# A change to a kernel

A Trainium2 kernel in raw Bass. Each change is traced through the code before it is run; then its result is given, and at the end why.

## The inputs

From the reference program:

~~~python
D_MODEL = 1024
BATCH = 1
SEQ = 1024
DEPTH = 2
N_MIXERS = 2
EPS = 1e-6
ATTN_HEADS = 16
ATTN_KV_HEADS = 4
ATTN_HEAD_DIM = D_MODEL // ATTN_HEADS
ATTN_GROUP = ATTN_HEADS // ATTN_KV_HEADS
WINDOW = 128
BLOCK = 128
ROPE_THETA = 500000.0
ROPE_DIM = ATTN_HEAD_DIM // 4
Q_W = ATTN_HEADS * ATTN_HEAD_DIM
KV_W = ATTN_KV_HEADS * ATTN_HEAD_DIM
MEM_LEN = 256
MEM_HEADS = 4
MEM_HEAD_DIM = 128
MEM_W = MEM_HEADS * MEM_HEAD_DIM
LRU_WIDTH = D_MODEL
LRU_BLOCKS = 8
LRU_BLOCK_DIM = LRU_WIDTH // LRU_BLOCKS
LRU_C = 8.0
CONV_WIDTH = 4
CONV_LEFT = (CONV_WIDTH - 1) // 2
ATTN_IN_W = Q_W + 2 * KV_W + MEM_W
LRU_IN_W = 2 * LRU_WIDTH + MEM_W
MIX_OUT_W = Q_W + MEM_W
D_FF = 4 * D_MODEL
NEG = -1e30
DEPTH_2 = 1
CHUNK = 64
GLA_HEADS = 4
GLA_DK = D_MODEL // 2
GLA_DV = D_MODEL
GLA_HEAD_DK = GLA_DK // GLA_HEADS
GLA_HEAD_DV = GLA_DV // GLA_HEADS
GATE_RANK = 16
GATE_TAU = 16.0
POOL_WIDTH = D_MODEL
POOL_WINDOWS = (2, 4, 8, 16)
POOL_GROUPS = len(POOL_WINDOWS)
N_BRANCHES = 2
def setup_inputs(seed=0):
    out = dict(first_inputs(seed))
    for name, value in second_inputs(seed + 1).items():
        if name != "x":
            out[name + "_2"] = value
    return out
def setup_inputs(seed=0):
    import zlib
    import numpy as np
    out = dict(_drawn_inputs(seed))
    spreads = {}
    factors = {'mem_norm': 4.922, 'attn_sinks': 8.0, 'lru_ba': 28.822, 'lru_bx': 6.35}
    for name, (base, spread) in spreads.items():
        noise = np.random.default_rng([zlib.crc32(name.encode()), seed]).standard_normal(out[name].shape)
        drawn = base * np.exp(spread * noise) if base else spread * noise
        out[name] = __import__('jax').numpy.asarray(drawn.astype(out[name].dtype))
    for name, factor in factors.items():
        out[name] = (out[name] * factor).astype(out[name].dtype)
    return out
~~~

## The kernel

This version passes the check below. Parts that the changes do not touch are left out, as marked.

~~~python
from contextlib import ExitStack, contextmanager
import numpy as np
import concourse.bass as bass
from concourse import mybir
F32 = mybir.dt.float32
F32R = mybir.dt.float32r
I32 = mybir.dt.int32
ALU = mybir.AluOpType
ACT = mybir.ActivationFunctionType
AX_X = mybir.AxisListType.X
P = 128
D = 1024
S = 1024
KT = D // P
NBLK = S // P
MEM = 256
MEM_HEADS = 4
HEADS = 16
EARLY = 6
KV = 4
HD = 64
SINK_SCALE = HD ** -0.5
# ... lines 23 to 31 left out
RANK = 16
# ... lines 33 to 45 left out
START, BASE, PREV = {}, {}, {}
_n, _done, _before = 0, {"act": 0, "dve": 0}, None
for _name, _count, _eng in PHASES:
    START[_name], BASE[_name], PREV[_name] = _n, dict(_done), _before
# ... lines 50 to 56 left out
LATE = ("nmlp0", "nmix1", "nmlp1", "nfin")
# ... lines 58 to 61 left out
VCOLS, _at = {}, 0
# ... lines 63 to 65 left out
    VCOLS[_name] = _at
    _at += _n
N_VEC = _at
CCOLS, _at = {}, 0
for _name, _n in (("ident", 128), ("ones", 128), ("perm", 128), ("dup", 256), ("freq", 1), ("half", 2)):
    CCOLS[_name] = _at
    _at += _n
N_CONST = _at
class Chain:
    def __init__(self, eng, sem):
        self.eng, self.sem, self.turn, self.per, self.n = eng, sem, None, 0, 0
    def link(self, ins):
        ins.then_inc(self.sem, 1)
        self.n += 1
        self.eng.wait_ge(self.sem, self.n if self.turn is None else self.turn * self.per + self.n)
    @contextmanager
    def loop(self, count, per):
        first = self.n
        with self.eng.Fori(0, count) as i:
            self.turn, self.per = i, per
            yield i
            assert self.n == first + per, (self.n - first, per)
        self.turn, self.n = None, first + per * count
def build(nc, xT, memT, pos, wjobs, lru_w, alpha_w, alpha_up, pool_w, vec, const, masks, pair_masks, inv_count,
          ln_rows, scratch, gate_tiles, kv_tiles, out):
    with ExitStack() as ctx:
        base = (nc.sbuf_base + 31) // 32 * 32
        def sb(name, shape, dt, at):
            return nc.alloc_sbuf_tensor_at(name, shape, dt, offset=base + at)
        def sem(name):
            return ctx.enter_context(nc.semaphore(name))
        KB = 1024
        X_AT, H_AT, U_AT, W_AT, R_AT = 0, 32 * KB, 96 * KB, 160 * KB, 184 * KB
        X = sb("X", [P, KT, S], F32, X_AT)
        Hhi = sb("Hhi", [P, KT, S], F32R, H_AT)
        Hlo = sb("Hlo", [P, KT, S], F32R, H_AT + 32 * KB)
# ... lines 102 to 104 left out
        whi = sb("whi", [P, 2, KT, P], F32R, W_AT + 8 * KB)
        wlo = sb("wlo", [P, 2, KT, P], F32R, W_AT + 16 * KB)
        T = sb("T", [P, 2, S], F32, R_AT)
        MK = sb("MK", [P, MEM_HEADS, MEM], F32, R_AT + 8 * KB)
        MV = sb("MV", [P, 2, MEM_HEADS, P], F32, R_AT + 12 * KB)
        vecs = sb("vecs", [P, N_VEC], F32, R_AT + 16 * KB)
        cst = sb("cst", [P, N_CONST], F32, R_AT + 17 * KB)
        stat = sb("stat", [P, 48], F32, R_AT + 19 * KB + 640)
        O_sb = sb("O_sb", [P, 2, P], F32, R_AT + 19 * KB + 832)
        probsT = sb("probsT", [P, 2, 3 * P], F32, R_AT + 20 * KB + 832)
        squares = sb("squares", [P, 2, S], F32, H_AT + 48 * KB)
        acc = sb("acc", [P, S], F32, H_AT + 56 * KB)
        rstd = sb("rstd", [P, S], F32, H_AT + 60 * KB)
        acc_late = sb("acc_late", [P, S], F32, U_AT + 60 * KB)
        r2 = sb("r2", [P, S], F32, R_AT + 19 * KB + 832)
        squares_1 = sb("squares_1", [P, 2, S], F32, R_AT + 8 * KB)
# ... lines 121 to 126 stand in the diff
        mixed = sb("mixed", [P, KT, S], F32, U_AT + 32 * KB)
        mo = sb("mo", [P, MEM_HEADS, S], F32, X_AT)
        MOhi = sb("MOhi", [P, MEM_HEADS, S], F32R, U_AT)
        MOlo = sb("MOlo", [P, MEM_HEADS, S], F32R, U_AT + 16 * KB)
        keys = sb("keys", [P, KV, S + 2 * P], F32, U_AT)
        vals = sb("vals", [P, NBLK + 2, KV * HD], F32, U_AT + 20 * KB)
        cos = sb("cos", [P, S], F32, X_AT + 16 * KB)
        sin = sb("sin", [P, S], F32, X_AT + 20 * KB)
        wmask = sb("wmask", [P, 3, 3 * P], F32, X_AT + 24 * KB)
        probs = sb("probs", [P, 2, 3 * P], F32, X_AT + 29 * KB)
# ... lines 137 to 181 left out
        both = sb("both", [P, KT, S], F32, H_AT)
# ... lines 183 to 194 left out
        G = ctx.enter_context(nc.psum_tensor("G", [P, 2, S], F32))
        AUX = ctx.enter_context(nc.psum_tensor("AUX", [P, 4, 512], F32))
        ident = cst[:, CCOLS["ident"]:CCOLS["ident"] + P]
        ones = cst[:, CCOLS["ones"]:CCOLS["ones"] + P]
        perm = cst[:, CCOLS["perm"]:CCOLS["perm"] + P]
        freq = cst[:, CCOLS["freq"]:CCOLS["freq"] + 1]
        def vcol(name, i):
            return vecs[:, VCOLS[name] + i:VCOLS[name] + i + 1]
        def dcol(name, i, width=1):
            return vecs[:, bass.ds(VCOLS[name] + i, width)]
        w_loaded = [sem("w_loaded0"), sem("w_loaded1")]
        w_hi = sem("w_hi")
        w_split = sem("w_split")
        job_done = sem("job_done")
        evac = {"act": sem("evac_act"), "dve": sem("evac_dve")}
        act_chain, dve_chain, pool_chain = sem("act_chain"), sem("dve_chain"), sem("pool_chain")
        tables = sem("tables")
        x_loaded = sem("x_loaded")
        x_back = [sem("x_back0"), sem("x_back1")]
        x_saved = sem("x_saved")
        mem_in, mem_ready = sem("mem_in"), sem("mem_ready")
        kv_saved, kv_in = sem("kv_saved"), sem("kv_in")
        pos_in, masks_in, pads = sem("pos_in"), sem("masks_in"), sem("pads")
        out_done = sem("out_done")
        norm_s = {k: sem(f"norm_{k}") for k in ("sq", "acc", "ssq", "var", "r", "t", "hi", "lo")}
# ... lines 220 to 225 stand in the diff
        up_hi, up_lo, up_sq = [sem("up_hi0"), sem("up_hi1")], [sem("up_lo0"), sem("up_lo1")], [sem("up_sq0"), sem("up_sq1")]
        early_hi, early_lo = sem("early_hi"), sem("early_lo")
        lw_in = [sem("lw_in0"), sem("lw_in1")]
        l_dec, l_xc, l_mm, l_sig, l_exp, l_a2, l_e, l_sq, l_ix, l_h, l_sum, l_y = (
            sem("l_" + k) for k in ("dec", "xc", "mm", "sig", "exp", "a2", "e", "sq", "ix", "h", "sum", "y"))
        l_dx, l_de = sem("l_dx"), sem("l_de")
        g_in, g_low, g_lowc, g_z, g_abs, g_min, g_zero = (sem("g_" + k) for k in ("in", "low", "lowc", "z", "abs", "min", "zero"))
        g_diff, g_exp, g_dq, g_dk, g_w, g_keep = (sem("g_" + k) for k in ("diff", "exp", "dq", "dk", "w", "keep"))
        g_vt, g_vc, g_kt, g_kc, g_up, g_st, g_o, g_oc = (sem("g_" + k) for k in ("vt", "vc", "kt", "kc", "up", "st", "o", "oc"))
# ... lines 235 to 244 left out
        o_tr, o_xt, o_ev, o_st, o_ag, o_sd, o_rs, o_ce, o_y = (
            sem("o_" + k) for k in ("tr", "xt", "ev", "st", "ag", "sd", "rs", "ce", "y"))
# ... lines 247 to 254 left out
        def wait_apart(eng, semaphore, value):
            eng.wait_ge(semaphore, value)
            eng.sem_inc(stood[eng], 1)
        def scored(par, u, width):
            return G[:, par, 0:width] if u % 3 == 2 else AUX[:, u % 3, 0:width]
        block = ctx.enter_context(nc.Block())
        @block.sync
        def _(sp):
# ... lines 263 to 271 left out
            for c in range(4):
                cols = slice(c * 2 * P, (c + 1) * 2 * P)
# ... lines 274 to 357 left out
        def _(pe):
            def psum_waits(name, l, par, own=None, other=None):
                e = EVAC[name]
                pe.wait_ge(evac[e], l + (1 + (BASE[name][e] if own is None else 0)) if own is None else own + l + 1)
                if PREV[name] not in (None, e):
                    o = PREV[name]
                    pe.wait_ge(evac[o], (2 + BASE[name][o] if other is None else other + 2) - (par == 0))
            def job_part(q, n, par, hi, lo, ready, kt=KT, width=S):
                half = min(width, 512)
                halves = width // half
                k, c = q // halves, q % halves
                if q == 0:
                    pe.wait_ge(w_split, n + 1)
                if c == 0 and ready is not None:
                    pe.wait_ge(*(ready(k) if callable(ready) else (ready[0], ready[1] + (k + 1))))
                cols = slice(c * half, (c + 1) * half)
                for j, (w, x) in enumerate(((whi, hi), (whi, lo), (wlo, hi))):
                    mm = pe.matmul(G[:, par, cols], w[:, par, k, :], x[:, k, cols],
                                   start=(k == 0 and j == 0), stop=(k == kt - 1 and j == 2))
                if q == kt * halves - 1:
                    mm.then_inc(job_done, 1)
            def job(n, par, hi, lo, ready, kt=KT, width=S):
                for q in range(kt * (width // min(width, 512))):
                    job_part(q, n, par, hi, lo, ready, kt, width)
            def next_part(q, n, par, shift, ready=None, eng="act"):
                if q == 0:
                    pe.wait_ge(evac[eng], n + shift)
                job_part(q, n, par, Hhi, Hlo, ready)
            def jobs(name, count, hi, lo, ready, after=None, **kw):
                with pe.Fori(0, count // 2) as i:
                    for par in range(2):
                        psum_waits(name, i * 2 + par, par)
                        job(i * 2 + (START[name] + par), par, hi, lo, ready, **kw)
                        if after:
                            after(i, par)
# ... lines 393 to 400 left out
            def mem_jobs(l, half, ready=None):
                n0 = START[f"mem{l}"] + 4 * half
                with pe.Fori(0, 2) as i:
                    for par in range(2):
                        pe.wait_ge(evac["act"], i * 2 + (n0 + par + 1))
                        pe.wait_ge(w_loaded[par], i * 16 + (n0 // 2 + 1) * 16)
                        for t in range(1 + half):
                            for k in range(KT):
# ... lines 409 to 414 left out
                                else:
                                    mm = pe.matmul(G[:, par, 0:MEM], wraw[:, par, k, :], mraw[:, k, :], start=(k == 0),
                                                   stop=(k == KT - 1))
                        mm.then_inc(job_done, 1)
            def attention(s, i, par, subs, nk, kop, vop, between, probs=probs, probsT=probsT, O_sb=O_sb):
                U = NBLK * subs
                dim = P // subs
                def scores(u):
                    b, h = u // subs, u % subs
                    if u >= 3:
                        pe.wait_ge(s["pr"], i * U + (u - 2))
                    pe.matmul(scored(par, u, nk * P), T[:, h, b * P:(b + 1) * P], kop(b),
                              start=True, stop=True).then_inc(s["sc"], 1)
                def turn(u):
                    pe.wait_ge(s["pr"], i * U + (u + 1))
                    if u:
                        pe.wait_ge(s["pc"], i * U + u)
                    for t in range(nk):
                        tr = pe.transpose(AUX[:, 2, t * P:(t + 1) * P], probs[:, u % 2, t * P:(t + 1) * P], ident)
                    tr.then_inc(s["pt"], 1)
                def weigh(u):
                    b, h = u // subs, u % subs
                    pe.wait_ge(s["pc"], i * U + (u + 1))
                    if h == 0 and b:
                        pe.wait_ge(s["os"], i * NBLK + b)
                    for t in range(nk):
                        mm = pe.matmul(AUX[:, 3, h * dim:(h + 1) * dim], probsT[:, u % 2, t * P:(t + 1) * P],
                                       vop(b, t), start=(t == 0), stop=(t == nk - 1))
                    mm.then_inc(s["pv"], 1)
                def turn_result(b):
                    pe.wait_ge(s["os"], i * NBLK + (b + 1))
                    if b:
                        pe.wait_ge(s["oc"], i * NBLK + b)
                    pe.transpose(G[:, par, 512:512 + P], O_sb[:, b % 2, :], ident).then_inc(s["ot"], 1)
# ... lines 449 to 463 left out
            def mem_attention(l):
                s, name = attns["am"], f"mq{l}"
                e = EVAC[name]
                shift = 1 + BASE[name][e] - START[name]
# ... lines 468 to 470 left out
                else:
                    psum_waits(name, 0, 0)
                    job(START[name], 0, Hhi, Hlo, (norm_s["lo"], tiles_before(f"nmix{l}")))
                def head_of(i, par, last=False):
                    head = i * 2 + par
                    after = head + (START[name] + 1)
                    pe.wait_ge(evac[e], i * 2 + (3 + BASE[name][e] + par))
                    if l and head:
                        pe.wait_ge(s["oc"], (MEM_HEADS + head) * NBLK)
# ... lines 480 to 482 left out
                    def between(u):
                        if last:
                            for q in range(max(2 * u - 4, 0), max(2 * u - 2, 0)):
                                next_part(q, after, 1 - par, shift, (early_lo, EARLY * l), e)
                        else:
                            for q in range(2 + 2 * u, min(4 + 2 * u, 16)):
                                next_part(q, after, 1 - par, shift, eng=e)
                    attention(s, head + MEM_HEADS * l, par, 1, 2,
                              lambda b: MK[:, bass.ds(head, 1), :].rearrange("p a n -> p (a n)"),
                              lambda b, t: MV[:, t, bass.ds(head, 1), :].rearrange("p a n -> p (a n)"), between,
                              *((probs1, probsT1, O_sb1) if l else ()))
                if l:
                    for head in range(MEM_HEADS):
                        head_of(head // 2, head % 2, head == MEM_HEADS - 1)
                else:
# ... lines 498 to 574 stand in the diff
                def up(c, i):
                    for par in range(2):
                        pe.wait_ge(evac["act"], c * 8 + i * 2 + (a0 + par + 1))
                        pe.wait_ge(evac["dve"], c * 8 + (d0 + 2 - (par == 0)))
                        job(c * 16 + i * 2 + (n0 + par), par, Hhi, Hlo, (norm_s["lo"], tiles_before(f"nmlp{l}")))
                def down(c):
                    with pe.Fori(0, 4) as i:
                        for par in range(2):
                            pe.wait_ge(evac["dve"], c * 8 + i * 2 + (d0 + par + 1))
                            pe.wait_ge(evac["act"], c * 8 + (a0 + 8 + 2 - (par == 0)))
                            job(c * 16 + i * 2 + (n0 + 8 + par), par, Uhi, Ulo, (up_lo[l], c * 8))
# ... lines 586 to 594 left out
            def lru():
                shift = 1 + BASE["lru"]["dve"] - START["lru"]
                def gates(par, dr):
                    for g in range(2):
                        for c in range(2):
                            mm = pe.matmul(AUX[:, 2 * g + c, :], lw[:, par, 2 * dr + g, :], xc[par][:, c * 512:(c + 1) * 512],
                                           start=True, stop=True)
                    mm.then_inc(l_mm, 1)
                def block_of(j, i, par, ahead=True):
# ... lines 604 to 612 left out
                    else:
                        psum_waits("mq1", 0, 0)
# ... lines 615 to 617 left out
                psum_waits("lru", 0, 0)
# ... lines 619 to 625 left out
            def gla():
# ... lines 627 to 630 left out
                for k in range(KT):
                    for c in range(2):
                        mm = pe.matmul(AUX[0:RANK, 2 + c, :], alow_w[:, k, :], X[:, k, c * 512:(c + 1) * 512],
# ... lines 634 to 636 left out
                shift = 1 + a0 - START["gla"]
# ... lines 638 to 642 left out
                for h in range(KV):
                    for c in range(2):
# ... lines 645 to 647 left out
                        mm = pe.matmul(AUX[:, 2 * (h % 2) + c, :], aup_w[:, h * P:(h + 1) * P], alow[:, c * 512:(c + 1) * 512],
# ... lines 649 to 819 left out
        def _(act):
# ... lines 821 to 869 left out
            def empty(n, par, dst, width=S):
                wait_apart(act, job_done, n + 1)
                act.copy(dst, G[:, par, 0:width]).then_inc(evac["act"], 1)
# ... lines 873 to 907 left out
            def attention(s, i, par, subs, nk, dst, scale, sink=None, probs=probs, probsT=probsT):
                U = NBLK * subs
                def exp(u):
                    if u >= 2:
                        act.wait_ge(s["pt"], i * U + (u - 1))
                    if u >= 4:
                        act.wait_ge(s["os"], i * NBLK + ((u - 4) // subs + 1))
                    wait_apart(act, s["mx"], i * U + (u + 1))
                    t = u % 4
                    negm = stat[:, 4 + t:5 + t]
                    if sink:
                        act.activation(stat[:, 12 + t:13 + t], sink(u % subs), ACT.Exp, bias=negm)
                        src = probs[:, u % 2, :]
                    else:
                        src = scored(par, u, nk * P)
                    act.activation(probs[:, u % 2, 0:nk * P], src, ACT.Exp, bias=negm, scale=scale,
                                   accum_out=stat[:, 8 + t:9 + t]).then_inc(s["pr"], 1)
                def copies(u):
                    act.wait_ge(s["pt"], i * U + (u + 1))
                    if u >= 2:
                        act.wait_ge(s["pv"], i * U + (u - 1))
                    act.copy(probsT[:, u % 2, 0:nk * P], AUX[:, 2, 0:nk * P]).then_inc(s["pc"], 1)
                def result(b):
                    wait_apart(act, s["ot"], i * NBLK + (b + 1))
                    act.copy(dst(b), G[:, par, 512:512 + P]).then_inc(s["oc"], 1)
# ... lines 933 to 941 left out
                result(NBLK - 1)
            def mem_attention(l):
                name = f"mq{l}"
                if l:
                    act.wait_ge(l_y, 2 + 7)
                with act.Fori(0, 2) as i:
                    for par in range(2):
                        head = i * 2 + par
                        if l == 0:
                            empty(i * 2 + (START[name] + par), par, T[:, 0, :])
                        attention(attns["am"], head + MEM_HEADS * l, par, 1, 2,
# ... lines 953 to 979 stand in the diff
                act.wait_ge(attns["am"]["oc"], (l + 1) * MEM_HEADS * NBLK)
                for k in range(EARLY, KT):
                    act.copy(Hhi[:, k, :], mixed[:, k, :]).then_inc(split_hi[l], 1)
                for k in range(MEM_HEADS):
                    act.copy(MOhi[:, k, :], mo[:, k, :]).then_inc(split_hi[l], 1)
                act.wait_ge(split_lo[l], KT - EARLY + MEM_HEADS)
                act.dma_start(X[:], xT if l == 0 else scratch[0]).then_inc(x_back[l], 16)
            def mlp(l):
                name = f"nmlp{l}"
                r = NORMS.index(name)
                for k in range(KT):
                    act.wait_ge(evac["dve"], 3 + BASE[f"wo_mem{l}"]["dve"] + k)
# ... lines 992 to 998 left out
                def up(c, i):
                    for par in range(2):
                        act.wait_ge(job_done, c * 16 + i * 2 + (n0 + par + 1))
                        act.activation(T[:, par, :], G[:, par, :], ACT.Relu).then_inc(evac["act"], 1)
                        wait_apart(act, evac["act"], c * 8 + i * 2 + (3 + BASE[f"up{l}0"]["act"] + par))
# ... lines 1004 to 1008 left out
                act.activation(r2[:], sums(S), ACT.Sqrt, bias=eps_col, scale=1.0 / D).then_inc(norm_s["r"], 1)
# ... lines 1010 to 1014 left out
            def lru():
# ... lines 1016 to 1020 left out
                def high_of(n, i, par):
                    act.wait_ge(w_split, n)
# ... lines 1023 to 1232 left out
        def _(dve):
# ... lines 1234 to 1282 left out
            def attention(s, i, par, subs, nk, scale, sink, O_sb=O_sb):
                U = NBLK * subs
                dim = P // subs
                def peak(u):
                    t = u % 4
                    mx, negm = stat[:, t:t + 1], stat[:, 4 + t:5 + t]
                    if sink and u >= 2:
                        dve.wait_ge(s["pt"], i * U + (u - 1))
                    wait_apart(dve, s["sc"], i * U + (u + 1))
                    if sink:
                        m = {0: 0, NBLK - 1: 2}.get(u // subs, 1)
                        chain.link(dve.tensor_tensor_reduce(probs[:, u % 2, :], scored(par, u, nk * P), wmask[:, m, :],
                                                            1.0, -3e38, ALU.add, ALU.max, mx))
                        dve.tensor_scalar(negm, mx, -scale, stat[:, 20 + u % subs:21 + u % subs], ALU.mult, ALU.min)\
                           .then_inc(s["mx"], 1)
                    else:
                        chain.link(dve.reduce_max(mx, scored(par, u, nk * P), AX_X))
                        dve.tensor_scalar(negm, mx, -scale, None, ALU.mult).then_inc(s["mx"], 1)
                def scale_out(b):
                    dve.wait_ge(s["pr"], i * U + (b + 1) * subs)
                    t = b * subs % 4
                    total = stat[:, 8 + t:8 + t + subs]
                    if sink:
                        chain.link(dve.tensor_tensor(total, total, stat[:, 12 + t:12 + t + subs], ALU.add))
                    inv = stat[:, 16 + t:16 + t + subs]
# ... lines 1308 to 1311 left out
                    dve.tensor_tensor(O_sb[:, b % 2, :].rearrange("p (h d) -> p h d", h=subs),
                                      AUX[:, 3, 0:P].rearrange("p (h d) -> p h d", h=subs),
                                      inv.rearrange("p (h a) -> p h a", a=1).broadcast_to([P, subs, dim]), ALU.mult)\
                       .then_inc(s["os"], 1)
# ... lines 1316 to 1326 left out
            def memory_queries(head):
                dve.wait_ge(job_done, START["mq1"] + head + 1)
                dve.tensor_tensor(T[:, 0, :], G[:, head % 2, :], rstd_1[:], ALU.mult).then_inc(evac["dve"], 1)
# ... lines 1330 to 1339 left out
            def angles():
                dve.wait_ge(pos_in, 16)
                turn = 2 * np.pi
# ... lines 1343 to 1346 left out
                a, k = mixed[:, 0, :], mixed[:, 1, :]
                chain.link(dve.tensor_copy(k, mixed[:, 2, :].bitcast(I32)))
                chain.link(dve.tensor_scalar(a, k, freq, None, ALU.mult))
                for n, (t, quarter) in enumerate(((mixed[:, 3, :], 0.0), (mixed[:, 4, :], 0.25))):
                    chain.link(dve.tensor_scalar(k, a, float(1.0 / turn), quarter, ALU.mult, ALU.add))
                    chain.link(dve.tensor_scalar(k, k, big, None, ALU.add))
                    chain.link(dve.tensor_scalar(k, k, -big, None, ALU.add))
                    chain.link(dve.scalar_tensor_tensor(t, k, -c1, a, ALU.mult, ALU.add))
                    chain.link(dve.scalar_tensor_tensor(t, k, -c2, t, ALU.mult, ALU.add))
                    chain.link(dve.scalar_tensor_tensor(t, k, -c3, t, ALU.mult, ALU.add))
# ... lines 1357 to 1388 stand in the diff
                def fold(k):
                    dve.wait_ge(norm_s["hi"], tiles_before(name) + k + 1)
                    if l:
                        ins = dve.tensor_tensor(Hlo[:, k, :], X[:, k, :], Hhi[:, k, :], ALU.subtract)
                    else:
                        ins = dve.scalar_tensor_tensor(Hlo[:, k, :], X[:, k, :], vcol("mix_norm", 8 + k), Hhi[:, k, :],
                                                       ALU.mult, ALU.subtract)
# ... lines 1396 to 1399 left out
                    else:
                        dve.tensor_tensor(acc_1, acc_1, squares_1[:, k % 2, :], ALU.add).then_inc(norm_s["acc"], 1)
                    dve.wait_ge(norm_s["acc"], r + k + 1)
                for m in range(KT):
                    dve.wait_ge(job_done, START[phase] + m + 1)
                    dve.wait_ge(evac["dve"], 2 + BASE[phase]["dve"] + m)
                    dve.tensor_tensor(T[:, 0, :], G[:, m % 2, :], r2[:], ALU.mult).then_inc(late_x, 1)
                    dve.wait_ge(late_x, 24 + 32 * l + m + 1)
                    dve.tensor_tensor(X[:, m, :], T[:, 0, :], X[:, m, :], ALU.add).then_inc(evac["dve"], 1)
# ... lines 1409 to 1411 left out
                dve.wait_ge(evac["dve"], 2 + BASE[phase]["dve"] + KT)
            def add_and_split(phase, name, gain):
                r = KT * NORMS.index(name)
                def fold(k):
# ... lines 1416 to 1421 left out
                    else:
                        dve.tensor_tensor(acc_late[:], acc_late[:], T[:, k % 2, :], ALU.add).then_inc(norm_s["acc"], 1)
                    dve.wait_ge(norm_s["acc"], r + k + 1)
                for m in range(KT):
                    dve.wait_ge(job_done, START[phase] + m + 1)
                    dve.tensor_tensor(X[:, m, :], G[:, m % 2, :], X[:, m, :], ALU.add).then_inc(evac["dve"], 1)
# ... lines 1428 to 1430 left out
                dve.wait_ge(evac["dve"], 2 + BASE[phase]["dve"] + KT)
# ... lines 1432 to 1560 left out
                    def between():
                        gate_of(j)
                        if g_ahead:
                            low_of(j * 2 + (L0 + 3), 1)
# ... lines 1565 to 1804 left out
    perm = np.zeros((P, P), np.float32)
    dup = np.zeros((P, 2, P), np.float32)
# ... lines 1807 to 1831 left out
    jobs = weight_jobs(a["w_mem_kv"][0]) + weight_jobs(a["w_mem_kv"][1])
# ... lines 1833 to 1888 left out
~~~

## The check

Each version is built for the chip and then run in the instruction-level simulator with its race detector on. The run must end, and the outputs must be finite and agree with the reference within bounds. A version can fail by a data race, a semaphore race, a deadlock, NaN or inf, wrong values, a read of memory that it has not written, or a refusal by the build. The simulator fills memory that was never written with NaN and refuses most reads of bytes that still belong to an earlier tile.

## Change 1, to the kernel above

~~~diff
--- before.py
+++ after.py
@@ -121,6 +121,8 @@
         acc_1 = T[:, 1, :]
         rstd_1 = sb("rstd_1", [P, S], F32, R_AT + 19 * KB + 832)
         eps_col = stat[:, 30:31]
+        Q = [sb("Q0", [P, 2, S], F32, R_AT + 8 * KB), T]
+        neg_sinks = sb("neg_sinks", [P, HEADS], F32, R_AT + 19 * KB + 544)
         mraw = sb("mraw", [P, KT, MEM], F32, U_AT)
         MK1 = sb("MK1", [P, MEM_HEADS, MEM], F32, U_AT + 12 * KB)
         MV1 = sb("MV1", [P, 2, MEM_HEADS, P], F32, U_AT + 16 * KB)
@@ -220,6 +222,7 @@
         def attn_sems(name):
             return {k: sem(f"{name}_{k}") for k in ("sc", "mx", "pr", "pt", "pc", "pv", "os", "ot", "oc")}
         attns = {n: attn_sems(n) for n in ("am", "aw")}
+        q_half, q_raw = sem("q_half"), sem("q_raw")
         trig, rot_sw, rot_ok = sem("trig"), sem("rot_sw"), sem("rot_ok")
         kdup, kcopied, vt, vcopied = sem("kdup"), sem("kcopied"), sem("vt"), sem("vcopied")
         split_hi, split_lo = [sem("split_hi0"), sem("split_hi1")], [sem("split_lo0"), sem("split_lo1")]
@@ -498,77 +501,161 @@
                     with pe.Fori(0, 2) as i:
                         for par in range(2):
                             head_of(i, par)
-            def rotate(r, e, between):
-                pe.wait_ge(evac["act"], e)
-                for c in range(2):
-                    mm = pe.matmul(AUX[:, c, :], perm, T[:, 0, c * 512:(c + 1) * 512], start=True, stop=True)
-                mm.then_inc(rot_sw, 1)
-                between()
-                pe.wait_ge(rot_ok, r + 1)
             def window():
+                s, U = attns["aw"], 2 * NBLK * KT
                 shift = 1 + BASE["k"]["act"] - START["k"]
-                for par in range(2):
-                    after = START["k"] + par + 1
-                    def between():
-                        for q in range(16):
-                            next_part(q, after, 1 - par, shift)
-                    rotate(par, 3 + BASE["k"]["act"] + par, between)
-                    for h in range(2):
-                        if h:
-                            pe.wait_ge(kcopied, 2 * par + h)
-                        at = CCOLS["dup"] + h * P
-                        for c in range(2):
-                            mm = pe.matmul(AUX[:, c, :], cst[:, at:at + P], T[:, 0, c * 512:(c + 1) * 512],
-                                           start=True, stop=True)
-                        mm.then_inc(kdup, 1)
-                    pe.wait_ge(kcopied, 2 * par + 2)
-                for par in range(2):
-                    for q in range(16):
-                        next_part(q, START["v"] + par + 1, 1 - par, shift)
-                    pe.wait_ge(evac["act"], 3 + BASE["v"]["act"] + par)
-                    if par:
-                        pe.wait_ge(vcopied, 1)
+                def rotated(src, psum):
+                    for c in range(2):
+                        mm = pe.matmul(psum[:, c, :], perm, src[:, 0, c * 512:(c + 1) * 512], start=True, stop=True)
+                    mm.then_inc(rot_sw, 1)
+                def doubled(src, h, psum):
+                    at = CCOLS["dup"] + h * P
+                    for c in range(2):
+                        mm = pe.matmul(psum[:, c, :], cst[:, at:at + P], src[:, 0, c * 512:(c + 1) * 512], start=True, stop=True)
+                    mm.then_inc(kdup, 1)
+                def part(name, j, q):
+                    next_part(q, START[name] + j, j, shift)
+                def turned(n, psum):
+                    pe.wait_ge(evac["act"], 3 + BASE["v"]["act"] + n)
                     for b in range(NBLK):
-                        at = (b % 4) * P
-                        tr = pe.transpose(AUX[:, b // 4, at:at + P], T[:, 0, b * P:(b + 1) * P], ident)
+                        tr = pe.transpose(psum[:, b // 4, b % 4 * P:(b % 4 + 1) * P], T[:, n, b * P:(b + 1) * P], ident)
                     tr.then_inc(vt, 1)
+                def query_part(p, c, k):
+                    n, par = START["q"] + p, p % 2
+                    if c == 0 and k == 0:
+                        pe.wait_ge(w_split, n + 1)
+                        pe.wait_ge(evac["act"], n + shift)
+                        if p >= 2:
+                            pe.wait_ge(s["pr"], (p - 1) * 2 * NBLK)
+                    if c == 1 and k == 0 and p >= 2:
+                        pe.wait_ge(s["oc"], (p - 1) * NBLK)
+                    cols = slice(c * 512, (c + 1) * 512)
+                    for j, (w, x) in enumerate(((whi, Hhi), (whi, Hlo), (wlo, Hhi))):
+                        mm = pe.matmul(G[:, par, cols], w[:, par, k, :], x[:, k, cols],
+                                       start=(k == 0 and j == 0), stop=(k == KT - 1 and j == 2))
+                    if k == KT - 1:
+                        mm.then_inc(job_done if c else q_half, 1)
+                def query_turn(p, c):
+                    if c:
+                        pe.wait_ge(evac["act"], 3 + BASE["q"]["act"] + p)
+                    else:
+                        pe.wait_ge(q_raw, p + 1)
+                    cols = slice(c * 512, (c + 1) * 512)
+                    pe.matmul(G[:, p % 2, cols], perm, Q[p % 2][:, 0, cols], start=True, stop=True).then_inc(rot_sw, 1)
+                pe.wait_ge(evac["act"], 3 + BASE["k"]["act"])
+                rotated(T, AUX[:, 0:2])
+                for q in range(16):
+                    part("k", 1, q)
+                pe.wait_ge(rot_ok, 1)
+                doubled(T, 0, AUX[:, 0:2])
+                doubled(T, 1, AUX[:, 2:4])
+                for q in range(8):
+                    part("v", 0, q)
+                pe.wait_ge(evac["act"], 4 + BASE["k"]["act"])
+                pe.wait_ge(kcopied, 1)
+                rotated(Q[0], AUX[:, 0:2])
+                for q in range(8, 16):
+                    part("v", 0, q)
+                pe.wait_ge(kcopied, 2)
+                pe.wait_ge(rot_ok, 2)
+                doubled(Q[0], 0, AUX[:, 2:4])
+                doubled(Q[0], 1, AUX[:, 0:2])
+                for q in range(8):
+                    part("v", 1, q)
+                pe.wait_ge(kcopied, 3)
+                turned(0, AUX[:, 2:4])
+                for q in range(8, 16):
+                    part("v", 1, q)
+                for k in range(KT):
+                    query_part(0, 0, k)
+                pe.wait_ge(kcopied, 4)
+                turned(1, AUX[:, 0:2])
+                for k in range(4):
+                    query_part(0, 1, k)
+                query_turn(0, 0)
+                for k in range(4, KT):
+                    query_part(0, 1, k)
+                for k in range(2):
+                    query_part(1, 0, k)
+                query_turn(0, 1)
+                for k in range(2, 5):
+                    query_part(1, 0, k)
                 pe.wait_ge(vcopied, 2)
                 pe.wait_ge(pads, 1)
-                def tile(g, par, last=False):
-                    p = g * 2 + par
-                    after = p + (START["q"] + 1)
-                    def turning():
-                        if not last:
-                            for q in range(6):
-                                next_part(q, after, 1 - par, shift)
-                    def between(u):
-                        if not last and 1 <= u <= 10:
-                            next_part(5 + u, after, 1 - par, shift)
-                    rotate(p + 2, p + (3 + BASE["q"]["act"]), turning)
-                    attention(attns["aw"], p, par, 2, 3,
-                              lambda b: keys[:, bass.ds(g, 1), b * P:(b + 3) * P].rearrange("p a n -> p (a n)"),
-                              lambda b, t: vals[:, b + t, bass.ds(g * HD, HD)], between)
-                with pe.Fori(0, KV - 1) as g:
-                    for par in range(2):
-                        tile(g, par)
-                for par in range(2):
-                    tile(KV - 1, par, last=(par == 1))
+                def scores(v):
+                    p, u = v // 16, v % 16
+                    b = u // 2
+                    if v >= 3:
+                        pe.wait_ge(s["pr"], v - 2)
+                    if u in (0, 8):
+                        pe.wait_ge(rot_ok, 2 + 2 * p + u // 8 + 1)
+                    pe.matmul(scored(p % 2, v, 3 * P), Q[p % 2][:, u % 2, b * P:(b + 1) * P], keys[:, p // 2, b * P:(b + 3) * P],
+                              start=True, stop=True).then_inc(s["sc"], 1)
+                def turn(v):
+                    pe.wait_ge(s["pr"], v + 1)
+                    if v:
+                        pe.wait_ge(s["pc"], v)
+                    for t in range(3):
+                        tr = pe.transpose(AUX[:, 2, t * P:(t + 1) * P], probs[:, v % 2, t * P:(t + 1) * P], ident)
+                    tr.then_inc(s["pt"], 1)
+                def weigh(v):
+                    p, b, h = v // 16, v % 16 // 2, v % 2
+                    pe.wait_ge(s["pc"], v + 1)
+                    if h == 0 and v:
+                        pe.wait_ge(s["os"], v // 2)
+                    for t in range(3):
+                        mm = pe.matmul(AUX[:, 3, h * HD:(h + 1) * HD], probsT[:, v % 2, t * P:(t + 1) * P],
+                                       vals[:, b + t, p // 2 * HD:(p // 2 + 1) * HD], start=(t == 0), stop=(t == 2))
+                    mm.then_inc(s["pv"], 1)
+                def turn_result(n):
+                    p = n // NBLK
+                    pe.wait_ge(s["os"], n + 1)
+                    if n:
+                        pe.wait_ge(s["oc"], n)
+                    if n % NBLK == 0:
+                        pe.wait_ge(rot_ok, 2 + 2 * p + 2)
+                    pe.transpose(G[:, p % 2, 512:512 + P], O_sb[:, n % 2, :], ident).then_inc(s["ot"], 1)
+                def beside(p, u):
+                    if p + 1 < KT:
+                        if 1 <= u <= 4:
+                            for k in range(2 * u - 2, 2 * u):
+                                if p or k >= 5:
+                                    query_part(p + 1, 0, k)
+                        elif 5 <= u <= 12:
+                            query_part(p + 1, 1, u - 5)
+                        if u in (6, 14):
+                            query_turn(p + 1, u // 14)
+                    elif u >= 4:
+                        if u == 4:
+                            psum_waits("wo_mixed0", 0, 0)
+                        job_part(u - 4, START["wo_mixed0"], 0, Hhi, Hlo, (early_lo, 0))
+                scores(0)
+                scores(1)
+                for v in range(U):
+                    if v + 2 < U:
+                        scores(v + 2)
+                    beside(v // 16, v % 16)
+                    turn(v)
+                    if v >= 3 and v % 2:
+                        turn_result((v - 3) // 2)
+                    if v:
+                        weigh(v - 1)
+                turn_result(U // 2 - 2)
+                weigh(U - 1)
+                turn_result(U // 2 - 1)
             def project_out(l):
                 name = f"wo_mixed{l}"
                 def ready(k):
                     return (early_lo, EARLY * l + k + 1) if k < EARLY else (split_lo[l], k - EARLY + 1)
-                if l:
-                    for q in range(12, 16):
-                        job_part(q, START[name], 0, Hhi, Hlo, ready)
-                    psum_waits(name, 1, 1)
-                    pe.wait_ge(attns["am"]["oc"], 2 * MEM_HEADS * NBLK)
-                    job(START[name] + 1, 1, Hhi, Hlo, ready)
-                    with pe.Fori(1, 4) as i:
-                        for par in range(2):
-                            psum_waits(name, i * 2 + par, par)
-                            job(i * 2 + (START[name] + par), par, Hhi, Hlo, ready)
-                else:
-                    jobs(name, 8, Hhi, Hlo, ready)
+                for q in range(12, 16):
+                    job_part(q, START[name], 0, Hhi, Hlo, ready)
+                psum_waits(name, 1, 1)
+                pe.wait_ge(*((attns["am"]["oc"], 2 * MEM_HEADS * NBLK) if l else (attns["aw"]["oc"], KT * NBLK)))
+                job(START[name] + 1, 1, Hhi, Hlo, ready)
+                with pe.Fori(1, 4) as i:
+                    for par in range(2):
+                        psum_waits(name, i * 2 + par, par)
+                        job(i * 2 + (START[name] + par), par, Hhi, Hlo, ready)
                 jobs(f"wo_mem{l}", 8, MOhi, MOlo, (split_lo[l], KT - EARLY), kt=4)
             def mlp(l):
                 n0, a0, d0 = START[f"up{l}0"], BASE[f"up{l}0"]["act"], BASE[f"up{l}0"]["dve"]
@@ -953,27 +1040,63 @@
                                   lambda b: mo[:, bass.ds(head, 1), b * P:(b + 1) * P].rearrange("p a n -> p (a n)"),
                                   MEM_SCALE, None, *((probs1, probsT1) if l else ()))
             def window():
+                s, U = attns["aw"], 2 * NBLK * KT
                 act.wait_ge(kv_saved, 32)
                 for n, t in enumerate((sin, cos)):
                     act.wait_ge(trig, n + 1)
                     chain.link(act.activation(t[:], mixed[:, 3 + n, :], ACT.Sin))
-                for par in range(2):
-                    empty(START["k"] + par, par, T[:, 0, :])
-                    for h in range(2):
-                        act.wait_ge(kdup, 2 * par + h + 1)
-                        act.copy(keys[:, 2 * par + h, P:P + S], AUX[:, 0:2, :].rearrange("p a n -> p (a n)"))\
-                           .then_inc(kcopied, 1)
-                for par in range(2):
-                    if par:
-                        act.wait_ge(vt, par)
-                    empty(START["v"] + par, par, T[:, 0, :])
-                act.wait_ge(vt, 2)
-                with act.Fori(0, KV) as g:
-                    for par in range(2):
-                        empty(g * 2 + (START["q"] + par), par, T[:, 0, :])
-                        attention(attns["aw"], g * 2 + par, par, 2, 3,
-                                  lambda b: mixed[:, bass.ds(g * 2 + par, 1), b * P:(b + 1) * P].rearrange("p a n -> p (a n)"),
-                                  SINK_SCALE, lambda h: dcol("sinks", g * 4 + (2 * par + h)))
+                def doubled(n, psum):
+                    act.wait_ge(kdup, n + 1)
+                    act.copy(keys[:, n, P:P + S], psum.rearrange("p a n -> p (a n)")).then_inc(kcopied, 1)
+                def query_raw(p, c):
+                    cols = slice(c * 512, (c + 1) * 512)
+                    if c:
+                        wait_apart(act, job_done, START["q"] + p + 1)
+                    else:
+                        wait_apart(act, q_half, p + 1)
+                    act.copy(Q[p % 2][:, 0, cols], G[:, p % 2, cols]).then_inc(evac["act"] if c else q_raw, 1)
+                empty(START["k"], 0, T[:, 0, :])
+                empty(START["k"] + 1, 1, Q[0][:, 0, :])
+                doubled(0, AUX[:, 0:2, :])
+                doubled(1, AUX[:, 2:4, :])
+                empty(START["v"], 0, T[:, 0, :])
+                doubled(2, AUX[:, 2:4, :])
+                doubled(3, AUX[:, 0:2, :])
+                empty(START["v"] + 1, 1, T[:, 1, :])
+                query_raw(0, 0)
+                query_raw(0, 1)
+                def exp(v):
+                    if v >= 2:
+                        act.wait_ge(s["pt"], v - 1)
+                    if v >= 4:
+                        act.wait_ge(s["os"], (v - 4) // 2 + 1)
+                    wait_apart(act, s["mx"], v + 1)
+                    t = v % 4
+                    negm = stat[:, 4 + t:5 + t]
+                    act.activation(stat[:, 12 + t:13 + t], vcol("sinks", v // 16 * 2 + v % 2), ACT.Exp, bias=negm)
+                    act.activation(probs[:, v % 2, :], probs[:, v % 2, :], ACT.Exp, bias=negm, scale=SINK_SCALE,
+                                   accum_out=stat[:, 8 + t:9 + t]).then_inc(s["pr"], 1)
+                def copies(v):
+                    act.wait_ge(s["pt"], v + 1)
+                    if v >= 2:
+                        act.wait_ge(s["pv"], v - 1)
+                    act.copy(probsT[:, v % 2, :], AUX[:, 2, 0:3 * P]).then_inc(s["pc"], 1)
+                def result(n):
+                    p, b = n // NBLK, n % NBLK
+                    wait_apart(act, s["ot"], n + 1)
+                    act.copy(mixed[:, p, b * P:(b + 1) * P], G[:, p % 2, 512:512 + P]).then_inc(s["oc"], 1)
+                exp(0)
+                for v in range(U):
+                    p, u = v // 16, v % 16
+                    if v + 1 < U:
+                        exp(v + 1)
+                    copies(v)
+                    if v >= 3 and v % 2:
+                        result((v - 3) // 2)
+                    if p + 1 < KT and u in (4, 12):
+                        query_raw(p + 1, u // 12)
+                result(U // 2 - 2)
+                result(U // 2 - 1)
             def project_out(l):
                 if l == 0:
                     act.wait_ge(attns["aw"]["oc"], KT * NBLK)
@@ -1357,32 +1480,77 @@
                     chain.link(dve.tensor_scalar(t, t, float(quarter * turn), float(np.float32(3.1415925)), ALU.add, ALU.min))
                     dve.tensor_scalar(t, t, -float(np.float32(3.1415925)), None, ALU.max).then_inc(trig, 1)
                     dve.wait_ge(trig, n + 1)
-            def rotate(r, heads=False):
-                dve.wait_ge(rot_sw, r + 1)
-                chain.link(dve.tensor_tensor(T[:, 1, :], AUX[:, 0:2, :].rearrange("p a n -> p (a n)"), sin[:], ALU.mult))
-                chain.link(dve.tensor_tensor(T[:, 0, :], T[:, 0, :], cos[:], ALU.mult))
-                if not heads:
-                    dve.tensor_tensor(T[:, 0, :], T[:, 0, :], T[:, 1, :], ALU.add).then_inc(rot_ok, 1)
-                    return
-                chain.link(dve.tensor_tensor(T[:, 0, :], T[:, 0, :], T[:, 1, :], ALU.add))
-                at = CCOLS["half"]
-                chain.link(dve.tensor_scalar(T[:, 1, :], T[:, 0, :], cst[:, at + 1:at + 2], None, ALU.mult))
-                dve.tensor_scalar(T[:, 0, :], T[:, 0, :], cst[:, at:at + 1], None, ALU.mult).then_inc(rot_ok, 1)
+            def rotate_keys(n, buf):
+                dve.wait_ge(rot_sw, n + 1)
+                chain.link(dve.tensor_tensor(buf[:, 1, :], AUX[:, 0:2, :].rearrange("p a n -> p (a n)"), sin[:], ALU.mult))
+                chain.link(dve.tensor_tensor(buf[:, 0, :], buf[:, 0, :], cos[:], ALU.mult))
+                dve.tensor_tensor(buf[:, 0, :], buf[:, 0, :], buf[:, 1, :], ALU.add).then_inc(rot_ok, 1)
+                dve.wait_ge(rot_ok, n + 1)
             def window():
+                s, U = attns["aw"], 2 * NBLK * KT
                 dve.wait_ge(masks_in, 16)
                 dve.wait_ge(act_chain, 2)
-                for r in range(2):
-                    rotate(r)
-                dve.wait_ge(rot_ok, 2)
-                for par in range(2):
-                    dve.wait_ge(vt, par + 1)
-                    dve.tensor_copy(vals[:, 1:NBLK + 1, par * P:(par + 1) * P],
-                                    AUX[:, 0:2, :].rearrange("p a (b n) -> p (a b) n", n=P)).then_inc(vcopied, 1)
-                with chain.loop(KV, 2 * (4 + 2 + 16 + 2 * NBLK)) as g:
-                    for par in range(2):
-                        rotate(g * 2 + (2 + par), True)
-                        attention(attns["aw"], g * 2 + par, par, 2, 3, SINK_SCALE,
-                                  lambda h: dcol("sinks", g * 4 + (2 * par + h)))
+                chain.link(dve.tensor_scalar(neg_sinks[:], vecs[:, VCOLS["sinks"]:VCOLS["sinks"] + HEADS], -1.0, None, ALU.mult))
+                rotate_keys(0, T)
+                rotate_keys(1, Q[0])
+                for n, psum in enumerate((AUX[:, 2:4, :], AUX[:, 0:2, :])):
+                    dve.wait_ge(vt, n + 1)
+                    dve.tensor_copy(vals[:, 1:NBLK + 1, n * P:(n + 1) * P], psum.rearrange("p a (b n) -> p (a b) n", n=P))\
+                       .then_inc(vcopied, 1)
+                def rotate(p, c):
+                    at, cols = CCOLS["half"], slice(c * 512, (c + 1) * 512)
+                    q0, q1 = (Q[p % 2][:, n, cols] for n in range(2))
+                    dve.wait_ge(rot_sw, 2 + 2 * p + c + 1)
+                    chain.link(dve.tensor_tensor(q1, G[:, p % 2, cols], sin[:, cols], ALU.mult))
+                    chain.link(dve.tensor_tensor(q0, q0, cos[:, cols], ALU.mult))
+                    chain.link(dve.tensor_tensor(q0, q0, q1, ALU.add))
+                def heads(p, c):
+                    at, cols = CCOLS["half"], slice(c * 512, (c + 1) * 512)
+                    q0, q1 = (Q[p % 2][:, n, cols] for n in range(2))
+                    chain.link(dve.tensor_scalar(q1, q0, cst[:, at + 1:at + 2], None, ALU.mult))
+                    dve.tensor_scalar(q0, q0, cst[:, at:at + 1], None, ALU.mult).then_inc(rot_ok, 1)
+                for c in range(2):
+                    rotate(0, c)
+                    heads(0, c)
+                def peak(v):
+                    t, p, b, h = v % 4, v // 16, v % 16 // 2, v % 2
+                    mx, negm = stat[:, t:t + 1], stat[:, 4 + t:5 + t]
+                    if v >= 2:
+                        dve.wait_ge(s["pt"], v - 1)
+                    wait_apart(dve, s["sc"], v + 1)
+                    m = {0: 0, NBLK - 1: 2}.get(b, 1)
+                    chain.link(dve.tensor_tensor_reduce(probs[:, v % 2, :], scored(p % 2, v, 3 * P), wmask[:, m, :],
+                                                        1.0, -3e38, ALU.add, ALU.max, mx))
+                    sink = neg_sinks[:, 2 * p + h:2 * p + h + 1]
+                    dve.tensor_scalar(negm, mx, -SINK_SCALE, sink, ALU.mult, ALU.min).then_inc(s["mx"], 1)
+                def scale_out(n):
+                    dve.wait_ge(s["pr"], 2 * n + 2)
+                    t = 2 * n % 4
+                    total, inv = stat[:, 8 + t:10 + t], stat[:, 16 + t:18 + t]
+                    chain.link(dve.tensor_tensor(total, total, stat[:, 12 + t:14 + t], ALU.add))
+                    chain.link(dve.reciprocal(inv, total))
+                    dve.wait_ge(s["pv"], 2 * n + 2)
+                    if n >= 2:
+                        dve.wait_ge(s["ot"], n - 1)
+                    dve.tensor_tensor(O_sb[:, n % 2, :].rearrange("p (h d) -> p h d", h=2),
+                                      AUX[:, 3, 0:P].rearrange("p (h d) -> p h d", h=2),
+                                      inv.rearrange("p (h a) -> p h a", a=1).broadcast_to([P, 2, HD]), ALU.mult)\
+                       .then_inc(s["os"], 1)
+                peak(0)
+                peak(1)
+                for v in range(U):
+                    p, u = v // 16, v % 16
+                    if v + 2 < U:
+                        peak(v + 2)
+                    if v and v % 2 == 0:
+                        scale_out(v // 2 - 1)
+                    if u in (7, 15) and p + 1 < KT:
+                        rotate(p + 1, u // 15)
+                    elif u == 8 and p + 1 < KT:
+                        heads(p + 1, 0)
+                    elif u == 0 and p:
+                        heads(p, 1)
+                scale_out(U // 2 - 1)
             def add_last_and_split(l):
                 name, phase = ("nfin", "down13") if l else ("nmix1", "down03")
                 r = KT * NORMS.index(name)
~~~

### Trace

1. Hunks in order.
- Buffers: `Q0` is 8 KiB at R_AT+8 KB, over MK and MV. `Q[1]` is T. `neg_sinks` is 64 bytes at R_AT+19 KB+544.
- Semaphores `q_half` and `q_raw` are new.
- PE `rotate`/`window` are replaced by one unrolled pipeline over AUX banks 0-3 and both halves of G. `project_out(0)` starts wo_mixed0 at part 12.
- ACT `window` is unrolled: `query_raw`, `exp`, `copies`, `result`.
- DVE `window` is unrolled: `rotate_keys`, `rotate`, `heads`, `peak`, `scale_out`.

2. Space. cst holds 128+128+128+256+1+2 = 643 words, 2572 bytes, so it ends at 19 KB+524. `neg_sinks` covers 544..608 and stat starts at 640, so there is no overlap. DVE writes `neg_sinks` through `chain.link` before `peak` reads it. Columns 2p+h run 0..15.

3. Does Q0 overwrite MK while it is live? Its first write is `empty(START["k"] + 1, 1, Q[0][:, 0, :])`, after job_done of k1. PE issues k1 after the layer-0 memory heads, and the Trainium skill's TensorE page says matmuls complete in program order. MV's bytes are written by `rotate_keys(1, Q[0])` after rot_sw 2, later still. When `kv_in` reloads MK is in left-out lines.

4. Keys. `rotated(T, AUX[:, 0:2])` gives rot_sw 1, and DVE answers with rot_ok 1. PE doubles into AUX 0:2 and 2:4 (kdup 1, 2). It waits kcopied 1 before the second rotation, and kcopied 2 plus rot_ok 2 before reusing the banks. ACT overwrites T[:,0] with v0 only after kdup 2. `turned(0, AUX[:, 2:4])` waits kcopied 3 and `turned(1, AUX[:, 0:2])` waits kcopied 4. All these bank reuses have a wait.

5. First query tile. `query_part(0,0,7)` raises q_half to 1, ACT copies G[:,0,0:512] and raises q_raw to 1, and `query_turn(0,0)` waits for it. The second half is still accumulating in the other bank. The PSUM page limits a first-matmul clear to one bank, so the open group survives. DVE's `2 + 2 * p + c + 1` gives rot_sw 3 and 4, which match. `scores(2)` enters G[:,0,0:384] after `scores(0)` waited for rot_ok 3, so DVE has finished reading that half.

6. Middle trip, p=1, v=16..31. `scores(17)` takes G[:,1,0:384] after rot_ok 5. `query_part(2,0,0)` at u=1 waits pr 16, so tile 0's scores have been read. `query_part(2,1,0)` at u=5 waits oc 8. `turn_result(7)` was issued at v=17, so that can be met. `query_turn(2,0)` at u=6 needs ACT's copy from u=4, and DVE rotates at u=7. Second-half heads arrive at the next tile's u=0, before scores at u=8 are issued at u=6 of that tile; PE simply waits there. No wait cycle appears: `scale_out(n)` at DVE trip 2n+2 needs pv 2n+2, which comes from PE trip 2n+2.

7. Stat and probs slots. `peak(v)` waits pt v-1, so probs[v%2] has been transposed. `exp(v)` waits os (v-4)//2+1, so the total in slot v%4 has been consumed. O_sb[n%2] is rewritten after ot n-1. These close.

8. wo_mixed0 inside tile 7 uses G[:,0,...]. Part 1 writes the half that holds tile 6's last result. `turn_result(56)` at v=115 (u=3) already waited oc 56, before u=4, so it closes. The producer of early_lo for layer 0 is left out.

9. Last trips of the result pipeline. U = 2·8·8 = 128, so results are n = 0..63. In the PE loop, `if v >= 3 and v % 2: turn_result((v - 3) // 2)` gives v=3 → 0, v=5 → 1, v=125 → 61, v=127 → 62. After the loop come `turn_result(U // 2 - 2)`, which is 62 again, then `weigh(U - 1)` and `turn_result(U // 2 - 1)`, which is 63. Result 62 is therefore transposed twice. ACT has the same count: `result((v - 3) // 2)` at v=127 is 62, followed by `result(U // 2 - 2)` = 62 and `result(U // 2 - 1)` = 63.

10. Does anything order the repeated transpose against ACT's first read? The first `turn_result(62)` waits os 63 and oc 62, writes G[:,1,512:640] and raises ot to 63. ACT's first `result(62)` waits ot 63, reads that region and raises oc to 63. The second `turn_result(62)` waits os 63 and oc 62 again, both already met. Between the two calls PE issues only `weigh(126)`, which waits pc 127 and os 63. pc 127 comes from `copies(126)`, before ACT reaches `result(62)`. So the second write into G[:,1,512:640] has no wait for ACT's read of the same bytes. The PSUM page treats a TensorE write against a ScalarE read of one bank and quadrant as a collision needing a semaphore guard.

11. What follows it. The second transpose raises ot to 64, so ACT's `result(63)`, waiting `ot` at 64, can pass before the transpose of O_sb[:,1,:] for n=63 is written. That one raises ot to 65. PE's `turn_result(63)` needs only oc 63, which ACT's first copy supplies, so its write is also unordered with ACT's second `result(62)` and with `result(63)`. Block 7 of mixed[:,7] may receive block 6's rows. The final waits on `attns["aw"]["oc"]` at 64 are met by 65 increments, so nothing hangs.

12. Forecast. The pipeline's steady state has a closing line for every reuse examined. The tail repeats result 62 on both PE and ACT, and the repeated PSUM write has no wait against the ACT read on any schedule. That unordered access is met before the stale copy of block 63 can reach an output, so a data race on G[:,1,512:640] is expected first, with wrong values behind it.

Verdict before the run: it fails with a data race (chance of passing: 4 in 100).

### Result

The version failed with a data race.

~~~text
PsumBankConflict: PSUM bank conflict (core 0): Activation READ(G) and the earlier PE WRITE(G) both use PSUM bank 3, partitions 0-31, and nothing orders them: the earlier instruction is PE instruction #2192 and engine Activation is only synchronized with PE instructions through #2188.
Prior Instruction I-3817 :  PE Matmult wait:S[aw_oc]>=62 out=[dt.float32@G_set+1536:[[2048, 128], [1, 128]]] in=[dt.float32@cst_61_set:[[643, 128], [1, 128]], dt.float32@O_sb_63_set:[[256, 128], [1, 128]]] start_tensor_calc=True stop_tensor_calc=True is_transpose=True tile_size=(128, 128) tile_position=(0, 0)  update:S[aw_ot]++1
Current Instruction I-11623 : ACT TensorCopy out=[dt.float32@mixed_77_set+7936:[[8192, 128], [1, 128]]] in=[dt.float32@G_set+1536:[[2048, 128], [1, 128]]]  update:S[aw_oc]++1
~~~

## Trying a fix

Steps 9 and 10 hold. Prior I-3817, waiting `aw_oc` at 62 and writing G+1536, is the repeated `turn_result(62)`; current I-11623, writing mixed+7936 (7·1024+6·128), is ACT's `result(62)`. Both loops already issue 62 at v=127, so both extra tail calls must go.

~~~diff
--- before.py
+++ after.py
@@ -641,5 +641,4 @@
                     if v:
                         weigh(v - 1)
-                turn_result(U // 2 - 2)
                 weigh(U - 1)
                 turn_result(U // 2 - 1)
@@ -1096,5 +1095,4 @@
                     if p + 1 < KT and u in (4, 12):
                         query_raw(p + 1, u // 12)
-                result(U // 2 - 2)
                 result(U // 2 - 1)
             def project_out(l):
~~~

PE and ACT then each issue results 0 to 63 once. `turn_result(63)` waits `oc` at 63, after ACT's read of result 62, and `result(63)` waits `ot` at 64, which only that transpose supplies. The final `oc` is 64, as `project_out` expects. `scale_out(63)` needs only `pv` 128, so no cycle appears. The risk left is a hidden fault after the window, in the wo_mixed0 handover or in left-out reloads over `Q0`; it looks small. Chance of passing: 88 in 100.

The patched version passed the check.

The run confirms the deletions in the simulator; the patched version was not run on a chip. They cure the fault and give up no overlap. Neither hunk was tested alone, and no other printed place shows the slip. The forecast's "`scale_out(63)` needs only `pv` 128" is false: it also waits `pr` 128 and `ot` 62. Both were already supplied by earlier work, so no cycle arises. The remark on reloads was a guess at left-out lines.

## Why change 1 failed

A PSUM region may be written again by TensorE only after a wait that covers ScalarE's last read of it; the repeated call waits for counts that were reached before that read. The rule rests on the code and the PSUM page. Before the change, ACT's shared `attention` closed with one `result(NBLK - 1)`. Removing only one side would leave the counts mismatched.

A run on a chip could go wrong too: the page says such an overlap raises `PSUM_COLLISION` and can return wrong data.

The trace in hindsight. The forecast reached the real cause. Steps 9 and 10 decided it.

Step 11 is false in "PE's `turn_result(63)` needs only oc 63": it also waits os 64, by `pe.wait_ge(s["os"], n + 1)`. DVE supplies that without ACT's repeated copy, so the race stands.

Step 11's stale block 7 was not observed, since the run stopped at the race. In the patched version ot 64 comes only from transpose 63. Steps 3 and 8 left doubts on left-out lines, the reload of MK and the producer of early_lo. The patched version, which differs only in the two deletions, settles both for the simulator.

To carry over. When a loop becomes a software pipeline with an epilogue, evaluate the last index the loop issues and the first the epilogue issues on every engine. A repeated index meets waits that are already satisfied and adds no order against the uses that follow its first issue.
